# A change to a kernel

A Trainium2 kernel in Tile for eight cores. Each change is traced through the code before it is run; then its result is given, and at the end why.

## The inputs

From the reference program:

~~~python
D_MODEL = 1024
BATCH = 1
SEQ = 2048
DEPTH = 1
CHUNK = 64
POOL_WIDTH = D_MODEL // 2
POOL_GROUPS = 4
POOL_GROUP_DIM = POOL_WIDTH // POOL_GROUPS
POOL_WINDOWS = (2, 4, 8, 16)
CONV_WIDTH = D_MODEL // 2
CONV_K = 31
D_FF = 4 * D_MODEL
IN_COLS = POOL_WIDTH + 2 * CONV_WIDTH + 2 * D_MODEL
EPS = 1e-6
kernel_name = "hybrid_pool_conformer_conv_gated_block"
_drawn_inputs = setup_float32
def setup_float32(seed: int = 0) -> dict:
    key = jax.random.key(0)
    ks = jax.random.split(key, 20)
    L, D = DEPTH, D_MODEL
    nrm = lambda k, shape, fan_in: jax.random.normal(k, shape, jnp.float32) * (fan_in ** -0.5)
    gain = lambda k, shape: 1.0 + 0.05 * jax.random.normal(k, shape, jnp.float32)
    return {
        "x": jax.random.normal(ks[0], (BATCH, SEQ, D), jnp.float32),
        "norm_mix_pre": gain(ks[1], (L, D)),
        "w_in": nrm(ks[2], (L, D, IN_COLS), D),
        "pool_w": nrm(ks[3], (L, POOL_GROUPS, POOL_GROUP_DIM, POOL_GROUP_DIM), POOL_GROUP_DIM),
        "pool_scale": gain(ks[4], (L, POOL_WIDTH)),
        "w_pool_out": nrm(ks[5], (L, POOL_WIDTH, D), POOL_WIDTH),
        "conv_w": nrm(ks[6], (L, CONV_K, CONV_WIDTH), CONV_K),
        "conv_b": 0.02 * jax.random.normal(ks[7], (L, CONV_WIDTH), jnp.float32),
        "conv_ln_g": gain(ks[8], (L, CONV_WIDTH)),
        "conv_ln_b": 0.02 * jax.random.normal(ks[9], (L, CONV_WIDTH), jnp.float32),
        "w_conv_out": nrm(ks[10], (L, CONV_WIDTH, D), CONV_WIDTH),
        "w_o": nrm(ks[11], (L, D, D), D),
        "norm_mix_post": gain(ks[12], (L, D)),
        "norm_mlp_pre": gain(ks[13], (L, D)),
        "w_up": nrm(ks[14], (L, D, D_FF), D),
        "w_down": nrm(ks[15], (L, D_FF, D), D_FF),
        "norm_mlp_post": gain(ks[16], (L, D)),
    }
def setup_float32(seed=0):
    import zlib
    import numpy as np
    out = dict(_drawn_inputs(seed))
    spreads = {}
    factors = {'conv_b': 3.583, 'conv_ln_b': 6.818}
    for name, (base, spread) in spreads.items():
        noise = np.random.default_rng([zlib.crc32(name.encode()), seed]).standard_normal(out[name].shape)
        drawn = base * np.exp(spread * noise) if base else spread * noise
        out[name] = __import__('jax').numpy.asarray(drawn.astype(out[name].dtype))
    for name, factor in factors.items():
        out[name] = (out[name] * factor).astype(out[name].dtype)
    return out
def setup_inputs():
    return {k: jnp.asarray(v).astype(jnp.bfloat16) for k, v in setup_float32(0).items()}
~~~

## The kernel

This version passes the check below.

~~~python
import contextlib
import numpy as np
import concourse.bass as bass
from concourse import mybir
from concourse.libnrt import PhysicalAddress, get_dma_mask_from_physical, logical_to_physical_core_id
BF = mybir.dt.bfloat16
F32 = mybir.dt.float32
ACT = mybir.ActivationFunctionType
ALU = mybir.AluOpType
D = 1024
S = 2048
R = 256
H = 32
HU = 16
RH = R + H
RU = R + HU
EPS = 1e-6
KB = 1024
VW = 284
def input_shard_spec():
    return {"x": (None, ("core_a", "core_b", "hbm"), None)}
def _consts():
    t = np.zeros((8, 128, 64), np.float32)
    for c in range(8):
        for g, w in enumerate((2, 4, 8, 16)):
            for i in range(16):
                t[c, :, g * 16 + i] = 1.0 / min(c * R + i + 1, w)
    return t
def _sums():
    p = np.arange(128)
    return (p[:, None] % 32 == p[None, :] % 32).astype(np.float32)
def kernel(tc, ins, outs):
    nc = tc.nc
    out = outs[0]
    x = ins["x"]
    pid_a = nc.scalar.partition_id()
    cst_d = nc.inline_tensor(_consts(), name="cst_tab")
    sum_d = nc.inline_tensor(_sums(), name="sum_tab")
    with contextlib.ExitStack() as ctx:
        cp = ctx.enter_context(tc.sbuf_pool(name="cp", bufs=1))
        sp = ctx.enter_context(tc.sbuf_pool(name="sp", bufs=2))
        E0 = 136 * KB
        SL = [8 * KB * i for i in range(13)]
        G0 = 104 * KB
        offs = {}
        def at(name, shape, dt_, off):
            offs[name] = off
            return cp.tile(shape, dt_, name=name, tag=name, offset=off)
        eoff = [E0]
        def seq(name, shape, dt_):
            n = mybir.dt.size(dt_)
            for d_ in shape[1:]:
                n *= d_
            t = at(name, shape, dt_, eoff[0])
            eoff[0] += (n + 31) // 32 * 32
            return t
        ps = ctx.enter_context(tc.psum_pool(name="ps", bufs=4))
        pn = ctx.enter_context(tc.psum_pool(name="pn", bufs=4))
        def pst(name, dt_=F32):
            return ps.tile([128, 512], dt_, name=name, tag="mm")
        def nat(name):
            return pn.tile([128, 512], F32, name=name, tag="nat")
        xa = seq("xa", [128, 2, D], BF)
        cst = seq("cst", [128, 64], F32)
        idf = seq("idf", [128, 128], F32)
        idb = seq("idb", [128, 128], BF)
        g1r = seq("g1r", [8, 128], BF)
        for i in range(2):
            for h in (0, 512):
                nc.sync.dma_start(out=xa[:, i, h:h + 512], in_=x[0, 128 * i:128 * i + 128, h:h + 512])
        nc.gpsimd.dma_start(out=g1r[:], in_=ins["norm_mix_pre"][0, :].rearrange("(r p) -> r p", p=128))
        nc.scalar.preload_act_table(ACT.Sigmoid)
        nc.gpsimd.memset(idb[:], 1.0)
        nc.gpsimd.affine_select(idb[:], idb[:], [[1, 128]], ALU.is_equal, 0.0, base=0, channel_multiplier=-1)
        cwr = seq("cwr", [128, 4, 32], BF)
        nc.gpsimd.memset(cwr[:], 0.0)
        w_in = ins["w_in"][0, :, :].rearrange("(k p) n -> p k n", p=128)
        def after(inst, prev):
            tc.add_manual_dep(inst.ins, prev.ins.name, mybir.DependencyInfo(mybir.DependencyClass.NoSync, mybir.DependencyReason.DATA), reason="order")
            return inst
        chain = []
        def big(t_ap, src, depth=2):
            d = nc.sync.dma_start(out=t_ap, in_=src)
            if len(chain) >= depth:
                tc.add_manual_dep(d.ins, chain[-depth], mybir.DependencyInfo(mybir.DependencyClass.Sync, mybir.DependencyReason.DATA), reason="load depth")
            chain.append(d.ins.name)
        def wload(src, k, n, nm, off, depth=2):
            t = at(nm, [128, k, n], BF, off)
            big(t[:], src, depth)
            return t
        wglu = []
        for c, cuts in ((1, (0, 1, 2, 4, 6, 8)), (0, (0, 2, 4, 6, 8))):
            t = at(f"wglu{c}", [128, 8, 512], BF, SL[c])
            for k0, k1 in zip(cuts, cuts[1:]):
                big(t[:, k0:k1, :], w_in[:, k0:k1, 512 + c * 512:1024 + c * 512], 6)
            wglu.append(t)
        wgate, wa = wglu
        cw = ins["conv_w"]
        for j in range(4):
            q0 = 1 if j == 0 else 0
            nc.sync.dma_start(out=cwr[16 * q0:128, j, :], in_=cw[0, 4 * q0 + j - 1:31:4, :].rearrange("q (G c) -> q G c", c=32))
        wpool = at("wpool", [128, 8, 512], BF, SL[2])
        for h in range(2):
            big(wpool[:, :, 256 * h:256 * h + 256], w_in[:, :, 256 * h:256 * h + 256], 5)
        vrow = seq("vrow", [24, 128], BF)
        for nm, r0, n in (("pool_scale", 0, 4), ("conv_b", 4, 4), ("conv_ln_g", 8, 4), ("conv_ln_b", 12, 4), ("norm_mlp_pre", 16, 8)):
            nc.sync.dma_start(out=vrow[r0:r0 + n, :], in_=ins[nm][0, :].rearrange("(r p) -> r p", p=128))
        wg = [wload(w_in[:, :, 1536 + 512 * i: 1536 + 512 * (i + 1)], 8, 512, f"wg{i}", SL[3 + i]) for i in range(2)]
        wg += [wload(w_in[:, :, 1536 + 512 * i: 1536 + 512 * (i + 1)], 8, 512, f"wg{i}", SL[3 + i]) for i in range(2, 4)]
        pw = seq("pw", [128, 4, 128], BF)
        nc.sync.dma_start(out=pw[:], in_=ins["pool_w"][0, :, :, :].rearrange("g c d -> c g d"))
        wpo = wload(ins["w_pool_out"][0, :, :].rearrange("(k p) n -> p k n", p=128), 4, 1024, "wpo", SL[7])
        wco = wload(ins["w_conv_out"][0, :, :].rearrange("(k p) n -> p k n", p=128), 4, 1024, "wco", SL[8])
        w_o = ins["w_o"][0, :, :].rearrange("(k p) n -> p k n", p=128)
        wo = [wload(w_o[:, 4 * i:4 * i + 4, :], 4, 1024, f"wo{i}", SL[9 + i]) for i in range(2)]
        w_up = ins["w_up"][0, :, :].rearrange("(k p) n -> p k n", p=128)
        def load_up(i):
            return wload(w_up[:, :, 512 * i:512 * (i + 1)], 8, 512, f"wup{i}", SL[(11, 0, 1, 2, 3, 4, 12, 5)[i]])
        wup = [load_up(0)]
        gpost = seq("gpost", [128, D], BF)
        nc.sync.dma_start(out=gpost[:], in_=ins["norm_mix_post"][0:1, :].to_broadcast([128, D]))
        ones = seq("ones", [128, 128], BF)
        nc.vector.memset(ones[:], 1.0)
        mhalf = seq("mhalf", [128, 2], F32)
        nc.vector.memset(mhalf[:], -0.5)
        epst = seq("epst", [128, 1], F32)
        nc.vector.memset(epst[:], EPS)
        warm = at("warm", [128, 512], BF, SL[12])
        nc.vector.memset(warm[:], 0.0)
        nc.vector.tensor_copy(idf[:], idb[:])
        eye = seq("eye", [128, 32], F32)
        nc.vector.tensor_tensor(eye[:], idf[:, 0:32], idf[:, 32:64], ALU.add)
        for b in (2, 3):
            leye = nc.vector.tensor_tensor(eye[:], eye[:], idf[:, 32 * b:32 * b + 32], ALU.add)
        hv = seq("hv", [128, 4, H], BF)
        hu = seq("hu", [128, 4, HU], F32)
        nc.vector.memset(hv[:], 0.0)
        nc.vector.memset(hu[:], 0.0)
        ROWS = ((0, 64), (64, 64), (128, 64), (192, 32), (224, 32))
        NG = len(ROWS)
        WID = [D * n // 128 for _, n in ROWS]
        goff = [128 * r0 for r0, _ in ROWS]
        everys = [at(f"every{i}", [128, 8, WID[i]], BF, G0 + goff[i]) for i in range(NG)]
        cc = ctx.enter_context(tc.collective(replica_groups=[list(range(8))], shared_outs=[t[:] for t in (hv, hu, *everys)], sems=2 + NG))
        def arms(engines):
            for arm in tc.SwitchCoreId(engines, n=256):
                rank = arm.logical % 8
                base = arm.logical - rank
                phys = [logical_to_physical_core_id(base + r, arm.node_id_4) for r in range(8)]
                yield arm, rank, phys
        def send(arm, phys, rank, to, dst, src, sem):
            pa = PhysicalAddress.from_phys(phys[to], node_id=arm.node_id_4)
            cc.remote_dma(dst, src, remote_sem=sem, pid=pa.pnc, routing_id=pa.rid, dma_engine_mask=get_dma_mask_from_physical(phys[rank], phys[to]))
        def count(phys, frm, to):
            return get_dma_mask_from_physical(phys[frm], phys[to]).bit_count()
        pw0 = pst("pwarm")
        for i in range(4):
            nc.tensor.matmul(pw0[:], lhsT=ones[:], rhs=warm[:], start=True, stop=True)
        def pow_half(dst, src, w):
            return nc.gpsimd.tensor_tensor(dst, src, mhalf[:src.shape[0], :w], ALU.pow)
        def small(nm):
            return sp.tile([128, 1], F32, name=nm, tag=nm)
        def mean_sq(sa, sb, nm, prev=None):
            ms = small(nm)
            f_ = nc.vector.tensor_scalar(sa[:], sa[:], 1.0 / D, EPS, ALU.mult, ALU.add)
            if prev:
                after(f_, prev)
            nc.vector.tensor_scalar(ms[:], sb[:], 1.0 / D, sa[:], ALU.mult, ALU.add)
            rs = sp.tile([128, 1], F32, name=nm + "r", tag=nm + "r")
            pow_half(rs[:], ms[:], 1)
            return rs
        def diag2(rs):
            hi = sp.tile([128, 128], BF, name="dfh", tag="dfh")
            lo = sp.tile([128, 128], BF, name="dfl", tag="dfl")
            nc.vector.tensor_scalar(hi[:], idb[:], rs, None, ALU.mult)
            nc.vector.scalar_tensor_tensor(lo[:], idf[:], rs, hi[:], ALU.mult, ALU.subtract)
            return hi, lo
        def spread(p, d2):
            f_ = nc.tensor.matmul(p, lhsT=ones[:], rhs=d2[0][:], start=True, stop=False)
            nc.tensor.matmul(p, lhsT=ones[:], rhs=d2[1][:], start=False, stop=True)
            return f_
        hT = seq("hT", [128, 8, R], BF)
        offM = eoff[0]
        eoff[0] += 4608
        offV = eoff[0]
        eoff[0] += 16 * KB + 1280
        jk = [at(f"jk{i}", [128, D], BF, offV + 2 * KB * i) for i in range(4)]
        g1T = seq("g1T", [128, 8], F32)
        sx = [[small(f"sx{i}{h}") for h in range(2)] for i in range(2)]
        def sumsq(i, dv=None, ac=None):
            d = nc.vector.tensor_tensor_reduce(jk[2 * i][:, :512], xa[:, i, :512], xa[:, i, :512], 1.0, 0.0, ALU.mult, ALU.add, sx[i][0][:])
            a = nc.scalar.activation(jk[2 * i + 1][:, :512], xa[:, i, 512:], ACT.Square, accum_out=sx[i][1][:])
            after(d, dv)
            if ac:
                after(a, ac)
        def rdiag(i):
            return diag2(mean_sq(sx[i][0], sx[i][1], f"n1{i}", dv)[:])
        sumsq(0, leye)
        pTs = [pn.tile([128, 2, R], BF, name="pT", tag="nat") for _ in range(4)]
        for i in range(2):
            for k in (0, 2, 1, 3, 4, 6, 5, 7):
                xt = nc.tensor.transpose(pTs[2 * (k // 4) + k % 2][:, k // 2 % 2, 128 * i:128 * i + 128], xa[:, i, k * 128:(k + 1) * 128], idb[:])
                if i == 0 and k == 7:
                    ptg = pst("ptg", BF)
                    after(nc.tensor.transpose(ptg[:, :8], g1r[:], idb[:8, :8]), xt)
                    nc.vector.tensor_copy(g1T[:], ptg[:, :8])
        for k in range(0, 8, 2):
            dv = nc.vector.tensor_scalar(hT[:, k, :], pTs[2 * (k // 4)][:, k // 2 % 2, :], g1T[:, k:k + 1], None, ALU.mult)
            ac = nc.scalar.activation(hT[:, k + 1, :], pTs[2 * (k // 4) + 1][:, k // 2 % 2, :], ACT.Copy, scale=g1T[:, k + 1:k + 2])
        sumsq(1, dv, ac)
        dfx = [rdiag(0), rdiag(1)]
        def mm(p, w, rhs, nk):
            for k in range(nk):
                nc.tensor.matmul(p, lhsT=w(k), rhs=rhs(k), start=(k == 0), stop=(k == nk - 1))
        v = seq("v", [128, 4, RH], BF)
        vs = seq("vs", [128, 4, R], BF)
        bc1 = seq("bc1", [128, R], F32)
        def scaled(p):
            t = sp.tile([128, R], F32, name="rl", tag="f1k", bufs=5)
            nc.vector.tensor_tensor(t[:], p[:, :R], bc1[:], ALU.mult)
            return t
        pgs = [pst("pg") for _ in range(4)]
        for k in range(8):
            for ct in range(4):
                lg = nc.tensor.matmul(pgs[ct][:, :R], lhsT=wgate[:, k, ct * 128:ct * 128 + 128], rhs=hT[:, k, :], start=(k == 0), stop=(k == 7))
        pas = {}
        def glu_a(c0, ks):
            if ks[0] == 0:
                pas[c0], pas[c0 + 1] = nat("pa"), nat("pa")
            for k in ks:
                for c_ in (c0, c0 + 1):
                    m_ = nc.tensor.matmul(pas[c_][:, :R], lhsT=wa[:, k, c_ * 128:c_ * 128 + 128], rhs=hT[:, k, :], start=(k == 0), stop=(k == 7))
            return m_
        lg = glu_a(0, range(0, 2))
        pbx = nat("pbx")
        for i in range(2):
            after(spread(pbx[:, i * 128:i * 128 + 128], dfx[i]), lg)
        nc.scalar.copy(bc1[:], pbx[:, :R])
        hTn = at("hTn", [128, 8, R], BF, SL[1])
        for k in range(8):
            nc.gpsimd.tensor_tensor(hTn[:, k, :], hT[:, k, :], bc1[:], ALU.mult)
        sgs = []
        for ct in range(4):
            sg = sp.tile([128, R], BF, name="sg", tag="bh", bufs=4)
            lsg = nc.scalar.activation(sg[:], scaled(pgs[ct])[:], ACT.Sigmoid)
            sgs.append(sg)
        glu_a(0, range(2, 8))
        for ct in range(4):
            if ct == 2:
                glu_a(2, range(8))
            pa = pas[ct]
            nc.vector.tensor_tensor(v[:, ct, H:], scaled(pa)[:], sgs[ct][:], ALU.mult)
            if ct == 2:
                pt = pst("pt", BF)
                nc.tensor.transpose(pt[:, 128:256], cwr[:].rearrange("p j c -> p (j c)"), idb[:])
                wq = seq("wq", [128, 128], BF)
                nc.vector.tensor_copy(wq[:], pt[:, 128:256])
                wst = at("wst", [128, 128, 32], BF, SL[12])
                for h in range(4):
                    hs = slice(32 * h, 32 * h + 32)
                    nc.gpsimd.tensor_tensor(wst[:, hs, :], eye[:, None, :].to_broadcast([128, 32, 32]),
                                            wq[:, hs, None].to_broadcast([128, 32, 32]), ALU.mult)
        V = at("V", [128, 4, 4, VW], BF, offV)
        offs["ups"] = offV
        sga = at("sga", [128, 8, R], BF, offV + 9088)
        sgb = at("sgb", [128, 8, R], BF, offV + 9088 + 4 * KB)
        after(nc.scalar.dma_start(out=cst[:], in_=cst_d[bass.ds(pid_a, 1), :, :].rearrange("o p f -> (o p) f")), lsg)
        vsd = seq("vsd", [128, 4, H], BF)
        nc.vector.tensor_copy(vsd[:], v[:, :, R:])
        for arm, rank, phys in arms([mybir.EngineType.Pool]):
            if rank < 7:
                send(arm, phys, rank, rank + 1, hv[:], vsd[:], cc.sems[0])
            else:
                cc.wait_entry_barrier(synchronizes=[hv[:]])
            if rank > 0:
                cc.wait_inc(cc.sems[0], count(phys, rank - 1, rank), acquire=[hv[:]])
        us = []
        usd = seq("usd", [128, 4, HU], F32)
        for g in range(4):
            pu = pst("pu")
            mm(pu[:, :R], lambda k: wpool[:, k, g * 128:(g + 1) * 128], lambda k: hT[:, k, :], 8)
            u = at(f"u{g}", [128, RU], F32, offM + 1152 * g)
            lu = nc.vector.tensor_tensor(u[:, HU:], pu[:, :R], bc1[:], ALU.mult)
            nc.scalar.copy(usd[:, g, :], u[:, RU - HU:])
            us.append(u)
        vT = seq("vT", [128, 24], F32)
        pt2 = pst("pt", BF)
        nc.tensor.transpose(pt2[:, :24], vrow[:], idb[:24, :24])
        nc.vector.tensor_copy(vT[:], pt2[:, :24])
        for arm, rank, phys in arms([mybir.EngineType.Pool]):
            if rank < 7:
                send(arm, phys, rank, rank + 1, hu[:], usd[:], cc.sems[1])
            if rank > 0:
                cc.wait_inc(cc.sems[1], count(phys, rank - 1, rank), acquire=[hu[:]])
        def replicas(g, js):
            for j in js:
                replicas.last = nc.vector.tensor_copy(V[32 * j:32 * j + 32, g, :, :], v[32 * g:32 * g + 32, :, 1 + j:1 + j + VW])
        pooled = seq("pooled", [128, 4, R], BF)
        mixed = seq("mixed", [128, 4, R], BF)
        vcb = seq("vcb", [128, 4, R], BF)
        vsq = seq("vsq", [128, 4, R], BF)
        def gates(dst, half, ts, prev=None):
            for t in ts:
                pgt = pst("pgt")
                w = wg[half * 2 + t // 4]
                for k in range(8):
                    nc.tensor.matmul(pgt[:, :R], lhsT=w[:, k, (t % 4) * 128:(t % 4) * 128 + 128], rhs=hTn[:, k, :], start=(k == 0), stop=(k == 7))
                sg_ = nc.scalar.activation(dst[:, t, :], pgt[:, :R], ACT.Sigmoid)
                if prev:
                    after(sg_, prev)
        gates(sga, 0, range(4))
        after(nc.vector.tensor_copy(v[:, :, 0:H], hv[:]), lu)
        for i in range(8):
            if i < 7:
                gates(*((sga, 0, [4 + i]) if i < 4 else (sgb, 1, [i - 4])))
            replicas(i // 2, (0, 1) if i % 2 == 0 else (2, 3))
        accv, accq = [], []
        for ct in range(4):
            pc = pst("pc")
            for q in range(8):
                for g in range(4):
                    nc.tensor.matmul(pc[32 * g:32 * g + 32, :R], lhsT=wst[:, q * 16 + ct * 4 + g, :], rhs=V[:, g, ct, 4 * q:4 * q + R],
                                     start=(q == 0), stop=(q == 7), tile_position=(0, 32 * g))
            nc.scalar.activation(vsq[:, ct, :], pc[:, :R], ACT.Square, bias=vT[:, 4 + ct:5 + ct])
            nc.vector.tensor_scalar(vcb[:, ct, :], pc[:, :R], vT[:, 4 + ct:5 + ct], None, ALU.add)
            if ct in (1, 2):
                for src, acc, eng in ((vcb, accv, nc.vector), (vsq, accq, nc.gpsimd)):
                    acc.append(sp.tile([128, R], F32, name="acc", tag="f1k", bufs=5) if ct == 1 else sp.tile([128, R], BF, name="acb", tag="acb", bufs=2))
                    eng.tensor_tensor(acc[-1][:], src[:, 0, :] if ct == 1 else acc[0][:], src[:, ct, :], ALU.add)
        for g in (3, 2, 1, 0):
            eng = nc.gpsimd if g < 3 else nc.vector
            u = us[g]
            ch = eng.tensor_copy(u[:, 0:HU], hu[:, g, :])
            if g == 3:
                after(ch, replicas.last)
            cur, lo = u, 0
            for j in range(g + 1):
                sh = 1 << j
                nxt = sp.tile([128, RH], F32, name=f"ws{j}", tag="wsd" if g == 3 else "wsp")
                lo += sh
                eng.tensor_tensor(nxt[:, lo:RU], cur[:, lo:RU], cur[:, lo - sh:RU - sh], ALU.add)
                cur = nxt
            wn = 2 << g
            tmp = sp.tile([128, 16], F32, name="ptmp")
            eng.tensor_tensor(tmp[:], cur[:, HU:HU + 16], cst[:, g * 16:16 + g * 16], ALU.mult)
            eng.tensor_tensor(pooled[:, g, 0:16], tmp[:], u[:, HU:HU + 16], ALU.subtract)
            lp = nc.vector.scalar_tensor_tensor(pooled[:, g, 16:], cur[:, HU + 16:RU], 1.0 / wn, u[:, HU + 16:], ALU.mult, ALU.subtract)
        gates(sgb, 1, [3])
        st = pst("st")
        for c0, ts in ((0, (vcb[:, 3, :], accv[1][:])), (R, (vsq[:, 3, :], accq[1][:]))):
            for i in range(2):
                nc.tensor.matmul(st[:, c0:c0 + R], lhsT=ones[:], rhs=ts[i], start=(i == 0), stop=(i == 1))
        mu = seq("mu", [128, R], F32)
        lmu = nc.scalar.activation(mu[:], st[:, 0:R], ACT.Copy, scale=1.0 / 512)
        var = seq("var", [128, R], F32)
        nc.vector.tensor_tensor(var[:], mu[:], mu[:], ALU.mult)
        nc.vector.scalar_tensor_tensor(var[:], st[:, R:], 1.0 / 512, var[:], ALU.mult, ALU.subtract)
        lvar = nc.vector.tensor_scalar(var[:], var[:], 0.0, None, ALU.max)
        lts = after(nc.scalar.preload_act_table(ACT.Abs_reciprocal_sqrt), lmu)
        lrs = var
        lars = nc.scalar.activation(lrs[:], var[:], ACT.Abs_reciprocal_sqrt, bias=epst[:])
        lts = after(nc.scalar.preload_act_table(ACT.Sigmoid), lars)
        for g in range(4):
            pm = nat("pm")
            nc.tensor.matmul(pm[:, :R], lhsT=pw[:, g, :], rhs=pooled[:, g, :], start=True, stop=True)
            lmx = after(nc.vector.tensor_scalar(mixed[:, g, :], pm[:, :R], vT[:, g:g + 1], None, ALU.mult), lvar)
        cen = []
        for ct in range(4):
            t1 = sp.tile([128, R], F32, name="cen", tag="f1k", bufs=5)
            c_ = nc.gpsimd.tensor_tensor(t1[:], vcb[:, ct, :], mu[:], ALU.subtract)
            cen.append(t1)
        gates(sgb, 1, range(4, 8), lts)
        yls = at("yl", [128, 4, R], BF, offV)
        for ct in range(4):
            lyl = after(nc.vector.tensor_tensor(yls[:, ct, :], cen[ct][:], lrs[:], ALU.mult), lmx)
        for ct in range(4):
            yl = yls[:, ct, :]
            t4 = sp.tile([128, R], BF, name="ln4", tag="bh", bufs=4)
            lid = nc.scalar.activation(t4[:], yl, ACT.Sigmoid, scale=vT[:, 8 + ct:9 + ct], bias=vT[:, 12 + ct:13 + ct])
            ya = sp.tile([128, R], BF, name="ya", tag="acb", bufs=2)
            lya = nc.gpsimd.tensor_scalar(ya[:], yl, vT[:, 8 + ct:9 + ct], vT[:, 12 + ct:13 + ct], ALU.mult, ALU.add)
            after(nc.vector.tensor_tensor(vs[:, ct, :], ya[:], t4[:], ALU.mult), lyl)
        wup += [load_up(i) for i in range(1, 8)]
        after(nc.scalar.preload_act_table(ACT.Abs_reciprocal_sqrt), lid)
        def rrms(dst, src, bias, scale=1.0 / D):
            nc.scalar.activation(dst, src, ACT.Abs_reciprocal_sqrt, scale=scale, bias=bias)
        mg = at("mg", [128, 8, R], BF, offM)
        for t in range(8):
            pA = pst("pA")
            mm(pA[:, :R], lambda k: wpo[:, k, t * 128:(t + 1) * 128], lambda k: mixed[:, k, :], 4)
            nc.vector.tensor_tensor(mg[:, t, :], pA[:, :R], sga[:, t, :], ALU.mult)
        for t in range(8):
            pB = pst("pB")
            mm(pB[:, :R], lambda k: wco[:, k, t * 128:(t + 1) * 128], lambda k: vs[:, k, :], 4)
            t5 = sp.tile([128, R], BF, name="mb", tag="bh", bufs=4)
            nc.vector.tensor_tensor(t5[:], pB[:, :R], sgb[:, t, :], ALU.mult)
            nc.vector.tensor_tensor(mg[:, t, :], t5[:], mg[:, t, :], ALU.add)
        w_dn = ins["w_down"][0, :, :].rearrange("(k p) n -> p k n", p=128)
        def load_dn(i):
            return wload(w_dn[:, 4 * i:4 * i + 4, :], 4, 1024, f"wdn{i}", SL[(6, 7, 8, 9, 10, 11, 0, 1)[i]])
        wdn = [load_dn(i) for i in range(3)]
        x1 = at("x1", [128, 2, D], F32, offs["pooled"])
        x1b = at("x1b", [128, 2, D], BF, offs["v"])
        h2T = at("h2T", [128, 8, R], BF, offs["hT"])
        r24 = seq("r24", [128, 2, 2], F32)
        ups = at("ups", [128, 32, R], BF, offV)
        rs_o = [None, None]
        po_sq = {}
        def oproj(rt, h, ks=range(8)):
            hs = slice(h * 512, h * 512 + 512)
            if ks[0] == 0:
                po_sq[rt, h] = (nat("po"), small("ss" + "ab"[h]))
            po, sq = po_sq[rt, h]
            for k in ks:
                nc.tensor.matmul(po[:], lhsT=mg[:, k, rt * 128:(rt + 1) * 128], rhs=wo[k // 4][:, k % 4, hs], start=(k == 0), stop=(k == 7))
            if ks[-1] == 7:
                jk = sp.tile([128, D], BF, name="junk", tag="junk", bufs=1)
                nc.scalar.activation(jk[:, :512], po[:], ACT.Square, accum_out=sq[:])
                nc.vector.tensor_tensor(x1[:, rt, hs], po[:], gpost[:, hs], ALU.mult)
        def onorm(rt):
            sa, sb = po_sq[rt, 0][1], po_sq[rt, 1][1]
            rs_o[rt] = small(f"rso{rt}")
            nc.vector.tensor_scalar(sa[:], sa[:], 1.0 / D, EPS, ALU.mult, ALU.add)
            rrms(rs_o[rt][:], sb[:], sa[:])
            for h in range(2):
                hs = slice(h * 512, h * 512 + 512)
                nc.vector.scalar_tensor_tensor(x1b[:, rt, hs], x1[:, rt, hs], rs_o[rt][:], xa[:, rt, hs], ALU.mult, ALU.add)
        def trans(rt):
            for h in range(2):
                p = ps.tile([128, 4, 128], BF, name="p2T", tag="mm")
                for k in range(4):
                    nc.tensor.transpose(p[:, k, :], x1b[:, rt, (h * 4 + k) * 128:(h * 4 + k + 1) * 128], idb[:])
                if h == 0:
                    nc.vector.tensor_tensor(h2T[:, 0:4, rt * 128:(rt + 1) * 128], p[:], vT[:, 16:20, None].to_broadcast([128, 4, 128]), ALU.mult)
                else:
                    for k in range(4, 8):
                        nc.scalar.activation(h2T[:, k, rt * 128:(rt + 1) * 128], p[:, k - 4, :], ACT.Copy, scale=vT[:, 16 + k:17 + k])
        def norm2(rt):
            jk = sp.tile([128, D], BF, name="junk", tag="junk", bufs=1)
            s2 = small("s2")
            nc.scalar.activation(jk[:], x1b[:, rt, :], ACT.Square, accum_out=s2[:])
            nc.vector.tensor_scalar(s2[:], s2[:], 1.0 / D, EPS, ALU.mult, ALU.add)
            nc.vector.reciprocal(r24[:, rt, 0:1], s2[:])
            nc.vector.scalar_tensor_tensor(r24[:, rt, 1:2], r24[:, rt, 0:1], 1.0 / D, r24[:, rt, 0:1], ALU.mult, ALU.mult)
        def up_mm(p, f, rs_):
            w = wup[f // 4]
            mm(p, lambda k: w[:, k, (f % 4) * 128:(f % 4) * 128 + 128], lambda k: h2T[:, k, rs_], 8)
        def up_quad(rt, f0):
            p = nat("pq")
            for i in range(4):
                up_mm(p[:, i * 128:(i + 1) * 128], f0 + i, slice(rt * 128, rt * 128 + 128))
            return p
        def up_quad_evac(rt, f0, p):
            t = at(f"rl{rt}_{f0}", [128, 4, 128], F32, offs["mg"] + 2 * KB * (f0 // 4 % 2))
            nc.vector.tensor_scalar(t[:], p[:].rearrange("p (f r) -> p f r", f=4), 0.0, None, ALU.max)
            nc.scalar.activation(ups[:, f0:f0 + 4, rt * 128:(rt + 1) * 128], t[:], ACT.Square)
        oproj(0, 0)
        oproj(0, 1)
        onorm(0)
        oproj(1, 0)
        oproj(1, 1, range(0, 5))
        trans(0)
        oproj(1, 1, range(5, 8))
        onorm(1)
        norm2(0)
        q0 = [up_quad(0, 0), up_quad(0, 4)]
        trans(1)
        up_quad_evac(0, 0, q0[0])
        up_quad_evac(0, 4, q0[1])
        q0.append(up_quad(0, 8))
        norm2(1)
        q1 = [up_quad(1, 0)]
        up_quad_evac(0, 8, q0[2])
        for f0 in (4, 8):
            q1.append(up_quad(1, f0))
        for i in range(3):
            up_quad_evac(1, 4 * i, q1[i])
        wdn += [load_dn(i) for i in (3, 4, 5)]
        for f in range(12, 32):
            pf = pst("pf")
            up_mm(pf[:, :R], f, slice(0, R))
            rl = sp.tile([128, R], F32, name="rl", tag="f1k", bufs=5)
            lup = nc.vector.tensor_scalar(rl[:], pf[:, :R], 0.0, None, ALU.max)
            nc.scalar.activation(ups[:, f, :], rl[:], ACT.Square)
            if f in (15, 19):
                wdn.append(load_dn(6 + (f - 15) // 4))
            if f in (18, 22):
                rt = (f - 18) // 4
                after(nc.vector.scalar_tensor_tensor(x1[:, rt, :], x1[:, rt, :], rs_o[rt][:], xa[:, rt, :], ALU.mult, ALU.add), lup)
        assert eoff[0] <= 208 * KB - 15 * KB, eoff[0] / KB
        sums = seq("sums", [128, 128], F32)
        after(nc.gpsimd.dma_start(out=sums[:], in_=sum_d[:, :]), lya)
        gmlp = seq("gmlp", [128, D], BF)
        after(nc.gpsimd.dma_start(out=gmlp[:], in_=ins["norm_mlp_post"][0:1, :].to_broadcast([128, D])), lya)
        gms = {}
        for n in (64, 32):
            w_ = D * n // 128
            gms[n] = at(f"gm{n}", [128, w_], BF, offs["xa"] + (0 if n == 64 else KB))
            for q in range(128 // n):
                after(nc.vector.tensor_copy(gms[n][n * q:n * q + n, :], gmlp[n * q:n * q + n, w_ * q:w_ * q + w_]), lup)
        res, fgs, xg, rg = [], [], [], []
        for i, (r0, n) in enumerate(ROWS):
            w_ = WID[i]
            res.append(everys[i][:, 0, :])
            fgs.append(at(f"fg{i}", [128, w_], F32, SL[2] + goff[i] // 4))
            xg.append(at(f"xg{i}", [128, w_], F32, SL[3] + goff[i] // 4))
            rg.append(seq(f"rg{i}", [128, 2], F32))
            for q in range(128 // n):
                nc.vector.tensor_copy(rg[i][n * q:n * q + n, :], r24[r0 % 128:r0 % 128 + n, r0 // 128, :])
                nc.vector.tensor_copy(xg[i][n * q:n * q + n, :], x1[r0 % 128:r0 % 128 + n, r0 // 128, w_ * q:w_ * q + w_])
        nc.vector.tensor_scalar(sums[:], sums[:], rg[NG - 1][:, 1:2], None, ALU.mult)
        sqs = {}
        def dn(i, ks):
            r0, n = ROWS[i]
            w_ = WID[i]
            if ks[0] == 0:
                sqs[i] = (nat("pd"), small("ssq"))
            pd = sqs[i][0]
            for k in ks:
                for q in range(128 // n):
                    nc.tensor.matmul(pd[n * q:n * q + n, :w_], lhsT=ups[:, k, r0:r0 + n], rhs=wdn[k // 4][:, k % 4, w_ * q:w_ * q + w_],
                                     start=(k == 0), stop=(k == 31), tile_position=(0, n * q))
        def dn_sq(i):
            pd, sq = sqs[i]
            w_ = WID[i]
            jk = sp.tile([128, D], BF, name="junk", tag="junk", bufs=1)
            nc.scalar.activation(jk[:, :w_], pd[:, :w_], ACT.Square, accum_out=sq[:])
        def dn_sum(i):
            rs = small("rsd")
            sq = sqs[i][1]
            n = ROWS[i][1]
            if i == NG - 1:
                pt_ = pst("psum")
                nc.tensor.matmul(pt_[:, 0:1], lhsT=sums[:].bitcast(mybir.dt.float32r), rhs=sq[:].bitcast(mybir.dt.float32r), start=True, stop=True)
                rrms(rs[:], pt_[:, 0:1], epst[:], 1.0)
                return rs
            if n == 32:
                t = small("sqp")
                for p0, p1 in ((0, 64), (64, 0)):
                    nc.vector.tensor_tensor(t[p0:p0 + 64, :], sq[p0:p0 + 64, :], sq[p1:p1 + 64, :], ALU.add)
                sq = t
            o = small("sqo")
            for p0 in range(0, 128, n):
                p1 = p0 ^ n
                nc.vector.tensor_tensor(o[p0:p0 + n, :], sq[p0:p0 + n, :], sq[p1:p1 + n, :], ALU.add)
            rrms(rs[:], o[:], epst[:], rg[i][:, 1:2])
            return rs
        def dn_fg(i):
            pd = sqs[i][0]
            w_ = WID[i]
            nc.vector.scalar_tensor_tensor(fgs[i][:], pd[:, :w_], rg[i][:, 0:1], gms[ROWS[i][1]][:], ALU.mult, ALU.mult)
        def store(i, eng, qs):
            r0, n = ROWS[i]
            Q = 128 // n
            o = out[0, :, :].rearrange("(r x) (q c) -> q x r c", r=8, q=Q)[:, r0:r0 + n, :, :]
            if qs is None:
                eng.dma_start(out=o[:, :, 0, :], in_=everys[i][:, 0, :])
                return
            for q in qs:
                eng.dma_start(out=o[q][:, 1:, :], in_=everys[i][n * q:n * q + n, 1:, :])
        def gather(i):
            e_ = everys[i]
            Q = 128 // ROWS[i][1]
            last = [] if i == NG - 1 else []
            for arm, rank, phys in arms([mybir.EngineType.Pool, mybir.EngineType.SP] + last):
                if rank:
                    if i == NG - 1:
                        for j in range(i):
                            nc.gpsimd.memset(everys[j][0:1, 0, 0:1], 0.0)
                    send(arm, phys, rank, 0, e_[:, rank, :], res[i], cc.sems[2 + i])
                else:
                    store(i, nc.sync, None)
                    cc.wait_inc(cc.sems[2 + i], sum(count(phys, r, 0) for r in range(1, 8)), acquire=[e_[:, 1:, :]])
                    if i == NG - 1:
                        store(i, nc.sync, (0, 1, 2))
                        store(i, nc.gpsimd, (3,))
                    else:
                        store(i, nc.sync, range(Q))
        dn(0, range(32))
        dn_sq(0)
        dn_fg(0)
        for i in range(NG):
            if i + 1 < NG:
                dn(i + 1, range(8))
            rs = dn_sum(i)
            if i == NG - 1:
                dn_fg(i)
            nc.vector.scalar_tensor_tensor(res[i], fgs[i][:], rs[:], xg[i][:], ALU.mult, ALU.add)
            gather(i)
            if i + 1 < NG:
                dn(i + 1, range(8, 32))
                dn_sq(i + 1)
                if i + 2 < NG:
                    dn_fg(i + 1)
~~~

## The check

Each version is built for the chip and then run in the instruction-level simulator with its race detector on. The run must end, and the outputs must be finite and agree with the reference within bounds. A version can fail by a data race, a semaphore race, a deadlock, NaN or inf, wrong values, a read of memory that it has not written, or a refusal by the build. The simulator fills memory that was never written with NaN and refuses most reads of bytes that still belong to an earlier tile. Tile gives a tile its slot at its first write; tiles of one tag take their slots in the order in which the code first writes them, while other ready work may be reordered; a deadlock over slots is found when the kernel is built.

## Change 1, to the kernel above

~~~diff
--- before.py
+++ after.py
@@ -141,7 +141,7 @@
         WID = [D * n // 128 for _, n in ROWS]
         goff = [128 * r0 for r0, _ in ROWS]
         everys = [at(f"every{i}", [128, 8, WID[i]], BF, G0 + goff[i]) for i in range(NG)]
-        cc = ctx.enter_context(tc.collective(replica_groups=[list(range(8))], shared_outs=[t[:] for t in (hv, hu, *everys)], sems=2 + NG))
+        cc = ctx.enter_context(tc.collective(replica_groups=[list(range(8))], shared_outs=[t[:] for t in (hv, hu, *everys)], sems=3 + NG))
         def arms(engines):
             for arm in tc.SwitchCoreId(engines, n=256):
                 rank = arm.logical % 8
@@ -561,21 +561,26 @@
         def gather(i):
             e_ = everys[i]
             Q = 128 // ROWS[i][1]
-            last = [] if i == NG - 1 else []
-            for arm, rank, phys in arms([mybir.EngineType.Pool, mybir.EngineType.SP] + last):
+            parts = [(slice(0, 128), cc.sems[2 + i])] if i < NG - 1 else [(slice(64 * j, 64 * j + 64), cc.sems[2 + i + j]) for j in range(2)]
+            own = [mybir.EngineType.Activation] if i == NG - 1 else []
+            for arm, rank, phys in arms([mybir.EngineType.Pool, mybir.EngineType.SP] + own ):
                 if rank:
                     if i == NG - 1:
                         for j in range(i):
                             nc.gpsimd.memset(everys[j][0:1, 0, 0:1], 0.0)
-                    send(arm, phys, rank, 0, e_[:, rank, :], res[i], cc.sems[2 + i])
+                    for ps_, sem in parts:
+                        send(arm, phys, rank, 0, e_[ps_, rank, :], res[i][ps_, :], sem)
                 else:
-                    store(i, nc.sync, None)
-                    cc.wait_inc(cc.sems[2 + i], sum(count(phys, r, 0) for r in range(1, 8)), acquire=[e_[:, 1:, :]])
-                    if i == NG - 1:
-                        store(i, nc.sync, (0, 1, 2))
-                        store(i, nc.gpsimd, (3,))
-                    else:
-                        store(i, nc.sync, range(Q))
+                    store(i, nc.sync if i < NG - 1 else nc.scalar, None)
+                    for j, (ps_, sem) in enumerate(parts):
+                        cc.wait_inc(sem, sum(count(phys, r, 0) for r in range(1, 8)), acquire=[e_[ps_, 1:, :]])
+                        if i < NG - 1:
+                            store(i, nc.sync, range(Q))
+                        elif j == 0:
+                            store(i, nc.sync, (0,))
+                            store(i, nc.gpsimd, (1,))
+                        else:
+                            store(i, nc.sync, (2, 3))
         dn(0, range(32))
         dn_sq(0)
         dn_fg(0)
~~~

### Trace

1. The hunks in order.
- The collective now asks for `sems=3 + NG`: 8 semaphores, indices 0 to 7.
- `parts` is new. For i < 4 it is one entry (partitions 0:128, `cc.sems[2 + i]`). For i = 4 it is two entries (0:64 and 64:128) with `cc.sems[2 + i + j]`.
- `own` adds the Activation engine to the last switch; the always-empty `last` goes.
- The sender loops over `parts`, slicing both `e_` and `res[i]` by partition.
- On rank 0 the own-row store moves from SP to the scalar queue for i = 4. There is one `wait_inc` per part, and the last block's four stores are distributed over the two waits.

2. Semaphore indices. NG is 5. `cc.sems[0]` serves hv and `cc.sems[1]` serves hu. The gathers i = 0, 1, 2, 3 use 2, 3, 4, 5. The last uses 2+4+0 = 6 and 2+4+1 = 7. The top index is 7 and 3 + 5 = 8 were requested, so the index is in range and no two uses share a semaphore.

3. Trips of the sender loop. At i = 0, `parts` holds `slice(0, 128)` and sems[2]; `e_[0:128, rank, :]` is the old operand, and so is `res[0][0:128, :]`. At i = 2 the same holds with sems[4]. At i = 4, `WID[4]` is 1024·32/128 = 256, so `res[4]` is [128, 256], taken from `everys[4][:, 0, :]`. Part 0 sends [64, 256] from partitions 0 to 63, and part 1 sends [64, 256] from partitions 64 to 127. Source and destination shapes agree. The partition range comes from dim 0 alone, as the Trainium skill's SBUF page requires of a compute operand, and neither slice steps partitions in a later dim.

4. Does each semaphore reach exactly its awaited value? For sems[6], ranks 1 to 7 each issue one `send` with `get_dma_mask_from_physical(phys[rank], phys[0])`. Rank 0 waits for `sum(count(phys, r, 0) for r in range(1, 8))`, the bit counts of those same masks. For sems[7] the same seven ranks each issue one further send with the same masks. The expected sum is therefore right per part, provided that a send's increment follows its mask and not its partition count. The call passes the mask explicitly, and `count` takes no shape: the same formula serves hv ([128, 4, 32] bf16) and hu ([128, 4, 16] fp32), as well as both widths of gather. The 64 partitions also divide by 16, 8, 4 and 2. The printed lines give no shape dependence.

5. Could one half's completion satisfy the other half's wait? The Trainium skill's DMA page warns that two DMAs in flight sharing one semaphore can pass a wait before the first has landed. Here the halves have separate semaphores, and each is waited for in full over seven senders. Closed by `cc.sems[2 + i + j] ... for j in range(2)`.

6. Which bytes does each store read? For i = 4, n = 32 and Q = 4. q = 0 reads partitions 0 to 31, q = 1 reads 32 to 63, q = 2 reads 64 to 95, and q = 3 reads 96 to 127, all over slots 1 to 7.
- At j = 0 the acquire covers `e_[0:64, 1:, :]`, followed by `(0,)` on SP and `(1,)` on Pool: partitions 0 to 63, exactly covered.
- At j = 1 the acquire covers `e_[64:128, 1:, :]`, followed by `(2, 3)` on SP: partitions 64 to 127, exactly covered.
Every q occurs once, so no output row is lost or doubled. For i < 4 the inner loop has one trip, and `store(i, nc.sync, range(Q))` runs once after a full-width acquire, as before.

7. Does the SP store know of the wait? `acquire=` names the bytes as written by the wait, and the SP stores read those bytes afterwards in program order, so Tile inserts the cross-engine dependency. The Pool store of q = 1 is issued between the two waits. It depends on the first acquire only, and the second wait depends on remote senders that wait for nothing from rank 0 at this point. No cycle of waits is formed.

8. The own-row store on the scalar queue. It reads `everys[4][:, 0, :]`, written by the vector `scalar_tensor_tensor(res[i], ...)` immediately before `gather(i)`. Activation is in the switch's engine list through `own`, so the instruction stands in an arm that owns that engine. The DMA page treats ACT as a HWDGE issuer for plain copies, and source and destination are both bf16, so no cast is asked for. DRAM overlap: `o[:, :, 0, :]` is r = 0, and the other stores use `1:`, so the regions are disjoint. For other ranks the Activation arm is empty, as the SP arm already was for them in every gather.

9. Does Activation have work that the switch could cut off? Its last compute is `rrms(rs[:], pt_[:, 0:1], epst[:], 1.0)`, traced before the final gather. Nothing follows this gather on any engine, so the added switch cannot hold back work on which the store or the senders depend.

10. The memsets on the senders. For i = 4 they write `everys[j][0:1, 0, 0:1]` for j = 0 to 3, bytes that the earlier sends read as source. Tile makes them wait for those sends. They precede both new sends and do not touch `everys[4]`, so the new sends add no conflict. No later line overwrites the source bytes of either half.

11. Do remote writes collide on rank 0? Rank r writes slot r of `everys[4]`, with partitions split between its two sends; slot 0 is written locally. All fourteen remote regions are disjoint. `everys[4]` remains in `shared_outs`, so its registration is unchanged. SBUF use does not grow, because no tile is added.

12. Weighing. No value, address or count disagrees, and no race or waiting cycle emerged. The riskiest new access is the SP and Pool reading of the first half while the second may still be arriving; it is closed by `acquire=[e_[ps_, 1:, :]]` with its own semaphore, matching q = 0, 1 exactly. The remaining uncertainty is the builder's handling of a 64-partition remote send under the same mask and of the extra Activation arm. The forecast is a pass.

Verdict before the run: it passes the check (chance of passing: 82 in 100).

### Result

The version passed the check.

## Why change 1 passed

A near version failed with a semaphore race:

~~~text
concourse.bass_interp.WorkerRaceCondition: Worker process crashed during simulation: 1 (exit code 1)
Worker 1 raised bass_rust.SemaphoreRace: core 6 (I-2667) increments semaphore 101:collective_0_88 from 16 to 24 and is ordered neither after DVE's earlier waits for it nor after every update those waits counted: on hardware it may be what one of them saw instead.
~~~

From that version to this one:

~~~diff
--- before.py
+++ after.py
@@ -142,5 +142,5 @@
         goff = [128 * r0 for r0, _ in ROWS]
         everys = [at(f"every{i}", [128, 8, WID[i]], BF, G0 + goff[i]) for i in range(NG)]
-        cc = ctx.enter_context(tc.collective(replica_groups=[list(range(8))], shared_outs=[t[:] for t in (hv, hu, *everys)], sems=1 + NG))
+        cc = ctx.enter_context(tc.collective(replica_groups=[list(range(8))], shared_outs=[t[:] for t in (hv, hu, *everys)], sems=3 + NG))
         def arms(engines):
             for arm in tc.SwitchCoreId(engines, n=256):
@@ -562,6 +562,7 @@
             e_ = everys[i]
             Q = 128 // ROWS[i][1]
-            parts = [(slice(0, 128), cc.sems[i])] if i < NG - 1 else [(slice(64 * j, 64 * j + 64), cc.sems[i + j]) for j in range(2)]
-            for arm, rank, phys in arms([mybir.EngineType.Pool, mybir.EngineType.SP] ):
+            parts = [(slice(0, 128), cc.sems[2 + i])] if i < NG - 1 else [(slice(64 * j, 64 * j + 64), cc.sems[2 + i + j]) for j in range(2)]
+            own = [mybir.EngineType.Activation] if i == NG - 1 else []
+            for arm, rank, phys in arms([mybir.EngineType.Pool, mybir.EngineType.SP] + own ):
                 if rank:
                     if i == NG - 1:
@@ -571,5 +572,5 @@
                         send(arm, phys, rank, 0, e_[ps_, rank, :], res[i][ps_, :], sem)
                 else:
-                    store(i, nc.sync, None)
+                    store(i, nc.sync if i < NG - 1 else nc.scalar, None)
                     for j, (ps_, sem) in enumerate(parts):
                         cc.wait_inc(sem, sum(count(phys, r, 0) for r in range(1, 8)), acquire=[e_[ps_, 1:, :]])
~~~

The easiest place to break is the numbering of the semaphores. `cc.sems[0]` already counts the `hv` halo and `cc.sems[1]` the `hu` halo, and DVE reads both buffers (`nc.vector.tensor_copy(v[:, :, 0:H], hv[:])`, and for g = 3 the copy of `hu`). The line `cc.sems[2 + i]`, with `cc.sems[2 + i + j]` for the last block, puts the gathers on 2, 3, 4, 5 and 6, 7. With `sems=3 + NG`, eight exist, so no slot has two uses.

The near version used `cc.sems[i]`, so gathers 0 and 1 ran on the halo slots 0 and 1. Its message says core 6 raised a semaphore from 16 to 24 while ordered neither after DVE's earlier waits on it nor after every update that those waits counted. The receiver is likely rank 0, where gather sends land. Rank 0 gets no halo, but a reader after the join waits for the largest count over the arms, and the join pads rank 0 up to it. A gather send could then be what that wait saw.

The rule comes from the message; the Trainium skill's DMA page gives the related warning about two in-flight DMAs on one semaphore. In the passing version each half also has its own `acquire=[e_[ps_, 1:, :]]`, matching q = 0, 1 and q = 2, 3.

On a chip. No chip run of this version is shown, and a pass in the simulator leaves that open.

The trace in hindsight. The forecast was right. Step 2 decided it: it listed slots 0 and 1 for `hv` and `hu`, 2 to 5 for gathers 0 to 3, and 6 and 7 for the last, which recounts to eight. Step 4 rested on a guess, that a 64-partition send adds the same count as its mask; in the simulator the result settles it. It also settles step 12's doubt about the added Activation arm there. The trace did not consider that rank 0, which receives no halo, still has waits on slots 0 and 1 after the join.

To carry over. When a change renumbers the semaphores of a collective, list every use of each slot, including the padded waits of cores that receive nothing on it. Check that no remote send of a later phase adds to a slot on which an earlier phase's reader waits, unless it is ordered after that wait or after every increment that the wait counted.
